# A change to a kernel

A Trainium2 kernel in raw Bass. Each change is traced through the code before it is run; then its result is given, and at the end why.

## The inputs

From the reference program:

~~~python
D_MODEL = 1024
BATCH = 1
SEQ = 256
DEPTH = 1
D_MIX = D_MODEL
LRU_WIDTH = D_MIX // 4
LRU_BLOCKS = 4
LRU_CONV = 4
LRU_C = 8.0
HG_HEADS = 4
HG_DK = 64
HG_DV = 64
HG_CHUNK = 64
ATT_HEADS = 8
ATT_HD = 64
MOBA_BLOCK = 256
MOBA_TOPK = 3
Q_BLOCK = 64
D_FF = 4 * D_MODEL
EPS = 1e-6
NEG = -1e30
TINY = 1e-30
SPLITS = (LRU_WIDTH, LRU_WIDTH,
          HG_HEADS * HG_DK, HG_HEADS * HG_DK, HG_HEADS * HG_DV, HG_HEADS * HG_DV,
          ATT_HEADS * ATT_HD, ATT_HEADS * ATT_HD, ATT_HEADS * ATT_HD)
D_IN = sum(SPLITS)
D_OUT_CAT = LRU_WIDTH + HG_HEADS * HG_DV + ATT_HEADS * ATT_HD
GLA_HEADS = 4
GLA_DK = 128
GLA_DV = 256
GLA_RANK = 16
GLA_TAU = 16.0
GLA_CHUNK = 64
GLA_QK = GLA_HEADS * GLA_DK
GLA_V = GLA_HEADS * GLA_DV
SGU_GROUPS = 8
SGU_CH = D_MODEL // SGU_GROUPS
SGU_W = SGU_GROUPS * SGU_CH
SGU_CHUNK = 128
PEER_HEADS = 8
PEER_NKEYS = 128
PEER_NEXP = PEER_NKEYS * PEER_NKEYS
PEER_DQ = 256
PEER_TOPK = 16
PEER_BLOCK = 128
IN_WIDTH = sum(IN_SIZES)
def setup_inputs(seed=0):
    out = dict(first_inputs(seed))
    for name, value in second_inputs(seed + 1).items():
        if name != "x":
            out[name + "_2"] = value
    return out
def setup_inputs(seed=0):
    import zlib
    import numpy as np
    out = dict(_drawn_inputs(seed))
    spreads = {}
    factors = {'lru_ba': 8.0,
     'lru_bx': 8.0,
     'hg_norm_w': 4.724,
     'lru_out_norm': 2.936,
     'b_ada_2': 4.011,
     'norm1_w_2': 8.0,
     'b_alpha_2': 8.0,
     'gla_norm_w_2': 8.0,
     'sgu_ln_w_2': 8.0,
     'sgu_ln_b_2': 8.0,
     'sgu_b_2': 8.0,
     'norm2_w_2': 8.0,
     'peer_w_q_2': 8.0,
     'peer_keys1_2': 8.0,
     'peer_keys2_2': 8.0,
     'peer_down_2': 8.0,
     'peer_up_2': 8.0,
     'final_norm_w_2': 2.818}
    for name, (base, spread) in spreads.items():
        noise = np.random.default_rng([zlib.crc32(name.encode()), seed]).standard_normal(out[name].shape)
        drawn = base * np.exp(spread * noise) if base else spread * noise
        out[name] = __import__('jax').numpy.asarray(drawn.astype(out[name].dtype))
    for name, factor in factors.items():
        out[name] = (out[name] * factor).astype(out[name].dtype)
    return out
~~~

## The kernel

This version passes the check below. Parts that the changes do not touch are left out, as marked.

~~~python
import concourse.bass as bass
from concourse import mybir
from concourse.alu_op_type import AluOpType as ALU
from contextlib import ExitStack
import numpy as np
F32 = mybir.dt.float32
F32R = mybir.dt.float32r
U32 = mybir.dt.uint32
BF16 = mybir.dt.bfloat16
ACT = mybir.ActivationFunctionType
AX = mybir.AxisListType
P = 128
D = 1024
T = 256
TT = T // P
# ... lines 16 to 19 left out
R = 4
N_IN_F, N_IN_M, N_WOUT, N_FFN, N_IN2_F, N_IN2_M, N_WOUT2, N_WQ, N_PEER = 16, 8, 8, 32, 8, 48, 8, 16, NEXP_ROWS
T_IN_F = 0
T_IN_M = T_IN_F + N_IN_F
T_WOUT = T_IN_M + N_IN_M
T_FFN = T_WOUT + N_WOUT
T_IN2_F = T_FFN + 2 * N_FFN
T_IN2_M = T_IN2_F + N_IN2_F
T_WOUT2 = T_IN2_M + N_IN2_M
T_WQ = T_WOUT2 + N_WOUT2
# ... lines 30 to 34 left out
GROUPS = ["mix_T", "in_M", "y_T", "wout", "mlp_T", "ffn", "in2_T", "m_sv", "m_su", "m_v", "m_r",
          "m_ga", "m_gb", "merged_T", "wout2", "wq_T", "peer"]
TRANSPOSES = ["mix_T", "y_T", "mlp_T", "in2_T", "merged_T", "wq_T"]
# ... lines 38 to 40 left out
    before = GROUPS[:GROUPS.index(group)]
    if not before or group == "peer":
        return None
    last = before[-1]
    return ("turned_xg", turn(last[:-2], 4, bank + 1)) if last in TRANSPOSES else (READ_OUT[last], bank + 1)
def acc_filled(group, bank):
    before = GROUPS[:GROUPS.index(group)]
# ... lines 48 to 50 left out
for _name, _n in [("mix", 8), ("mlp", 8), ("n1", 8), ("n2", 8), ("ygain", 8), ("bada", 32), ("c", 8),
                  ("convw", 8), ("convb", 2), ("ba", 2), ("bx", 2), ("lam", 2), ("balpha", 4), ("sgb", 8)]:
# ... lines 53 to 74 left out
    def sync(self):
        self.eng.wait_ge(self.sem, self.n)
def build(nc, x, stream, ada, cols, rows, lru_w, hgmask, causal, alibi, iota, walr, wup, sguw, keys, out):
    ctx = ExitStack()
    with ctx:
# ... lines 80 to 82 left out
        def S(name):
            if name not in sems:
                sems[name] = ctx.enter_context(nc.semaphore(name))
            return sems[name]
# ... lines 87 to 94 left out
        xs = sb("xs", [P, TT * D])
# ... lines 96 to 100 left out
        xres = xs[:, :].rearrange("p (a d) -> p a d", a=TT)
        same_t = xs[:, 640:896].rearrange("p (a t) -> p a t", a=1)
        picks = xs[:, 0:640].bitcast(BF16).rearrange("p (s t) -> p s t", s=5)
        same = xs[:, 640:896].rearrange("p (t n) -> p t n", t=4)
        oneA = xs[:, 896:1664].bitcast(BF16).rearrange("p (r s t n) -> p r s t n", r=2, s=3, t=4)
        iot = xs[:, 1664:1792]
# ... lines 107 to 122 left out
        ones = take(128)
        neghalf, sil = st[:, 48:56], st[:, 56:64]
# ... lines 125 to 127 left out
        zF = take(4096, 16, T)
        zM = take(2048, TT, D)
        y = take(2048, TT, D)
        adar = take(4096, R, 1024)
        lw = take(256, 4, 64)
        c8 = take(2)
        tiny = take(16)
        xc, la, lb_, lc, ld, gy = (take(512, 2, T) for _ in range(6))
        ri = take(1024, 4, T)
        hk, hq, hb, h1, h2 = (take(512, 2, T) for _ in range(5))
        hdec = take(1024, 2, 512)
        hQ = take(1024, 2, 512)
        hK = take(1024, 2, 512)
# ... lines 141 to 152 left out
        mv, mr, mga, mgb, msu, msv = (take(2048, TT, D) for _ in range(6))
        t1, t2, t3, tG = (take(1024, 4, T) for _ in range(4))
        adar2 = arena[:, top[0] - 4096:top[0]].rearrange("p (r n) -> p r n", r=R)
        AT = take(1536, 12, P)
        go = take(2048, TT, D)
# ... lines 158 to 164 left out
        gss, grs = take(8), take(8)
# ... lines 166 to 193 left out
        bank = [ctx.enter_context(nc.psum_tensor(f"bank{i}", [P, 512], F32)) for i in range(8)]
        def c_(name, j=None, n=1):
            a, b = COLS[name]
            return col[:, a:b] if j is None else col[:, a + j:a + j + n]
# ... lines 198 to 202 left out
        ada_full = [S(f"ada_full{s}") for s in range(R)]
        hi_done, lo_done, tile_used = S("hi_done"), S("lo_done"), S("tile_used")
        acc_ready = S("acc_ready")
        ada_used = S("ada_used")
        block = ctx.enter_context(nc.Block())
        @block.sync
        def _(sp):
            def tile(slot, row, free):
# ... lines 211 to 217 stand in the diff
                tile(n, n * P, None)
            sp.dma_start(lw.rearrange("p a b -> p (a b)"), lru_w).then_inc(S("consts1_in"), 16)
            sp.dma_start(msk.rearrange("p a b -> p (a b)").bitcast(U32), hgmask).then_inc(S("consts1_in"), 16)
# ... lines 221 to 226 stand in the diff
                        sp.wait_ge(ada_used, i * R + (a - R + u + 1))
                        sp.dma_start(adar[:, u, :], ada[bass.ds(i * (R * P) + (a + u) * P, P), :])\
                            .then_inc(ada_full[u], 16)
# ... lines 230 to 245 stand in the diff
            sp.dma_start(rw.rearrange("p a b -> p (a b)"), rows[:, 2 * D:4 * D].to_broadcast([P, 2 * D]))\
                .then_inc(S("consts2_in"), 16)
            sp.dma_start(sgw.rearrange("p a b -> p (a b)"), sguw).then_inc(S("consts2_in"), 16)
            sp.dma_start(gla_w, rows[:, D:2 * D].to_broadcast([P, D])).then_inc(S("consts2_in"), 16)
            sp.dma_start(caus, causal).then_inc(S("consts2_in"), 16)
            with sp.Fori(0, (T_IN2_M + 40 - T_IN2_F - 8) // R) as i:
                for u in range(R):
                    tile(u, i * (R * P) + (T_IN2_F + 8 + u) * P, i * R + (T_IN2_F + 8 - R + u + 1))
# ... lines 254 to 266 stand in the diff
            sp.dma_start(x_spill, xs[:, :]).then_inc(S("spilled"), 16)
            sp.wait_ge(S("ada_out"), 12)
            sp.dma_start(g_spill, gate2).then_inc(S("spilled"), 16)
# ... lines 270 to 273 left out
            with sp.Fori(0, (T_UP + HALF - T_WQ) // R) as i:
                for u in range(R):
                    tile(u, i * (R * P) + (T_WQ + 8 + u) * P, i * R + (T_WQ + 8 - R + u + 1))
            sp.wait_ge(S("weighted"), 2 + N_PEER)
            sp.dma_start(xs[:, :], x_spill).then_inc(S("last_in"), 16)
# ... lines 279 to 281 left out
            with sp.Fori(0, (T_END - T_UP - HALF - 8) // R) as i:
# ... lines 283 to 289 left out
        def _(pool):
# ... lines 291 to 294 left out
            def los(a, b):
                with pool.Fori(0, (b - a) // R) as i:
# ... lines 297 to 299 left out
            def rstd(sem, count, src, dst, n, scale, done):
                pool.wait_ge(sem, count)
                own(nc.gpsimd.tensor_scalar(dst, src, scale, EPS, ALU.mult, ALU.add))
                own.sync()
                nc.gpsimd.tensor_tensor(dst, dst, neghalf[:, 0:n], ALU.pow).then_inc(done, 1)
# ... lines 305 to 310 stand in the diff
            for n in range(R):
                lo(n, n + 1)
# ... lines 313 to 316 left out
            los(T_WOUT + R, T_FFN + R)
            rstd(S("squares"), squared("mlp"), s_(SS["mlp"]), rs("mlp"), 2, 1.0 / D, S("roots"))
            los(T_FFN + R, T_IN2_F + R)
            rstd(S("squares"), squared("fin"), s_(SS["fin"]), rs("fin"), 2, 1.0 / D, S("roots"))
            rstd(S("squares"), squared("in2"), s_(SS["n1"]), rs("n1"), 2, 1.0 / D, S("roots"))
            los(T_IN2_F + R, T_IN2_M + 16 + R)
            rstd(S("squares"), squared("sgv"), s_(SS["sgv"]), rs("sgv"), 2, 1.0 / D, S("roots"))
            los(T_IN2_M + 16 + R, T_IN2_M + 44 + R)
            rstd(S("gla_ss"), 8, gss, grs, 8, 1.0 / 256, S("roots"))
            los(T_IN2_M + 44 + R, T_WOUT2 + R)
            los(T_WOUT2 + R, T_WQ + R)
            rstd(S("squares"), squared("wq"), s_(SS["n2"]), rs("n2"), 2, 1.0 / D, S("roots"))
            los(T_WQ + R, T_END)
            rstd(S("squares"), squared("last"), s_(SS["last"]), rs("last"), 2, 1.0 / D, S("roots"))
        @block.scalar
        def _(act):
# ... lines 333 to 337 left out
            def his(a, b):
                with act.Fori(0, (b - a) // R) as i:
# ... lines 340 to 345 left out
            def upper(name):
                for b in range(4):
# ... lines 348 to 355 stand in the diff
            upper("mix")
            act.wait_ge(S("col_in"), 16)
            nc.scalar.activation(sil, c_("c"), ACT.Sigmoid).then_inc(S("sil_sig"), 1)
            act.wait_ge(S("lam_abs"), 1)
            nc.scalar.activation(tiny[:, 0:2], tiny[:, 0:2], ACT.Exp, scale=-1.0).then_inc(S("lam_exp"), 1)
            his(R, T_WOUT + R)
            act.wait_ge(S("in_f"), 16)
            nc.scalar.activation(hk, zF[:, 6:8, :], ACT.Sigmoid, scale=-1.0).then_inc(S("hk_done"), 1)
            nc.scalar.activation(hq, zF[:, 4:6, :], ACT.Sigmoid).then_inc(S("hq_sig"), 1)
# ... lines 365 to 368 left out
            act.wait_ge(S("lru_gates"), 1)
            for c in range(2):
                nc.scalar.activation(ri[:, c, :], bank[4][:, c * T:(c + 1) * T], ACT.Sigmoid, bias=c_("ba", c))
            for c in range(2):
                last = nc.scalar.activation(ri[:, 2 + c, :], bank[5][:, c * T:(c + 1) * T], ACT.Sigmoid,
                                            bias=c_("bx", c))
            last.then_inc(S("ri_done"), 1)
            for k, src in enumerate((h1, h2)):
# ... lines 377 to 380 left out
            def level_dec(l):
                act.wait_ge(S("h_diff"), l + 1)
                if l == 7:
                    nc.scalar.activation(hdec[:, 1, 0:256], hdec[:, 1, 0:256], ACT.Exp, scale=-1.0)
                    nc.scalar.activation(hdec[:, 1, 256:512].rearrange("p (c t) -> p c t", c=2), hb[:, :, P:T],
# ... lines 386 to 419 left out
            his(T_WOUT + R, T_FFN + R)
            for tt in range(TT):
                act.wait_ge(S("x1_done"), 2 * tt + 2)
                sums(xres[:, tt, :], tt, D, xn, s_(SS["mlp"]), S("squares"))
# ... lines 424 to 429 left out
            def units(base, count, func, name):
# ... lines 431 to 438 left out
                with act.Fori(0, (count - 2) // 2) as j:
# ... lines 440 to 444 left out
            units(T_FFN, N_FFN, ACT.Relu, "ffn")
            for tt in range(TT):
                act.wait_ge(S("x2_done"), 2 * tt + 2)
                sums(xres[:, tt, :], tt, D, xn, s_(SS["fin"]), S("squares"))
            act.wait_ge(S("squares"), squared("fin"))
            for tt in range(TT):
                act.wait_ge(S("fin_done"), tt + 1)
                sums(xres[:, tt, :], tt, D, xn, s_(SS["n1"]), S("squares"))
# ... lines 453 to 463 left out
            his(T_IN2_F + R, T_IN2_M + 8 + R)
            read_out("m_sv", T_IN2_M + 8, msv, ACT.Gelu, st[:, 2 * SS["sgs"]:2 * SS["sgs"] + 4])
# ... lines 466 to 469 left out
            his(T_IN2_M + 8 + R, T_IN2_M + 16 + R)
            read_out("m_su", T_IN2_M + 16, msu, ACT.Gelu)
# ... lines 472 to 475 left out
            his(T_IN2_M + 16 + R, T_IN2_M + 24 + R)
# ... lines 477 to 482 left out
            his(T_IN2_M + 24 + R, T_IN2_M + 32 + R)
            act.wait_ge(S("r_out"), 4)
            nc.scalar.activation(xn, mr, ACT.Sigmoid).then_inc(S("r_sig"), 1)
            his(T_IN2_M + 32 + R, T_IN2_M + 40 + R)
            read_out("m_ga", T_IN2_M + 40, mga, ACT.Sigmoid)
# ... lines 488 to 494 left out
            his(T_IN2_M + 40 + R, T_IN2_M + 48 + R)
            read_out("m_gb", T_IN2_M + 48, mgb, ACT.Sigmoid)
            upper("merged")
            his(T_WOUT2 + R, T_WQ + R)
            for tt in range(TT):
                act.wait_ge(S("x3_done"), 2 * tt + 2)
                sums(xres[:, tt, :], tt, D, xn, s_(SS["n2"]), S("squares"))
            upper("wq")
            his(T_WQ + R, T_PEER + R)
# ... lines 504 to 512 left out
            with act.Fori(0, EXP_AT // R) as i:
# ... lines 514 to 517 left out
            with act.Fori(0, (HALF - EXP_AT) // R) as i:
# ... lines 519 to 521 left out
            with act.Fori(0, HALF // R) as i:
# ... lines 523 to 536 left out
            with act.Fori(0, HALF // R - 1) as i:
# ... lines 538 to 540 left out
            with act.Fori(0, HALF // R - 1) as i:
# ... lines 542 to 545 left out
            for tt in range(TT):
                act.wait_ge(S("x4_done"), 2 * tt + 2)
                sums(xres[:, tt, :], tt, D, fin_o, s_(SS["last"]), S("squares"))
        @block.tensor
        def _(pe):
            def f_tile(slot, count, dst, turned=None):
                pe.wait_ge(lo_done, count)
                for k in range(KC):
                    if turned and k % 2 == 0:
                        pe.wait_ge(S("turned_lo"), turn(turned, 4, k // 2 + 1))
# ... lines 556 to 560 left out
            def m_tile(slot, count, ah, al, group=None, start=False, final=False):
                pe.wait_ge(lo_done, count)
                start = start or group is not None
                for b in range(4):
                    tt, half = b // 2, b % 2
                    cs = slice(half * 512, (half + 1) * 512)
                    ts = slice(tt * P, (tt + 1) * P)
# ... lines 568 to 570 left out
                    nc.tensor.matmul(bank[b][:, :], ah[:, ts], whi[:, slot, cs], start=start, stop=False)
                    nc.tensor.matmul(bank[b][:, :], ah[:, ts], wlo[:, slot, cs], start=False, stop=False)
                    last = nc.tensor.matmul(bank[b][:, :], al[:, ts], whi[:, slot, cs], start=False, stop=final)
# ... lines 574 to 577 left out
            def m_group(a, group, turned=None):
                for k in range(KC):
                    if turned and k % 2 == 0:
                        pe.wait_ge(S("turned_lo"), turn(turned, 4, k // 2 + 1))
# ... lines 582 to 598 left out
            for n in range(2, R):
                pe.wait_ge(S("in_f"), n - 1)
                f_tile(n, n + 1, bank[4 + n % 2][:, 0:T])
            with pe.Fori(0, N_IN_F // R - 1) as i:
                for u in range(R):
# ... lines 604 to 623 stand in the diff
                    for j in range(2):
                        k = 2 * m + j
                        last = nc.tensor.matmul(bank[6 + g % 2][:, :], sil[:, k:k + 1].to_broadcast([P, P]),
                                                ring[:, n % R, j * 512:(j + 1) * 512],
                                                start=(k == 0), stop=(k == KC - 1))
                    last.then_inc(ada_used, 1)
                ada_at[0] += count
            def a_scores(h):
                ps = slice(64 * (h % 2), 64 * (h % 2) + 64)
                if h:
                    pe.wait_ge(S("a_max"), h)
                q_, k_ = zF[ps, 8 + h // 2, :], zF[ps, 12 + h // 2, :]
# ... lines 636 to 646 left out
            def a_values(h):
                pe.wait_ge(S("a_pT"), h + 1)
                v_ = slice(512 + 64 * h, 512 + 64 * h + 64)
                o_ = slice(64 * h, 64 * h + 64)
# ... lines 651 to 654 left out
            def level_scores(l):
                pe.wait_ge(S("h_qk"), l + 1)
# ... lines 657 to 660 left out
                if l == 8:
                    for c in range(2):
                        for odd in range(2):
                            ps = slice(64 * odd, 64 * odd + 64)
                            cs = slice(c * P, (c + 1) * P)
                            last = nc.tensor.matmul(bank[4 + odd][:, cs], hdec[ps, 1, 0:256][:, cs],
                                                    hdec[ps, 1, 256:512][:, cs], start=True, stop=True)
# ... lines 668 to 670 left out
                src_k, src_q = (hK[:, (l - 1) % 2, :], hQ[:, (l - 1) % 2, :]) if l else \
                    (hk.rearrange("p a b -> p (a b)"), hq.rearrange("p a b -> p (a b)"))
                for n in range(4):
                    tt, c = n // 2, n % 2
                    for odd in range(2):
                        ps = slice(64 * odd, 64 * odd + 64)
                        cs = slice(c * T + tt * P, c * T + (tt + 1) * P)
                        last = nc.tensor.matmul(bank[4 + odd][:, n * P:(n + 1) * P], src_k[ps, cs],
                                                src_q[ps, cs], start=True, stop=True)
                        if n == 3:
                            last.then_inc(S("h_sc"), 1)
# ... lines 682 to 692 stand in the diff
                        a_scores(l + 2)
                    a_values(l)
            pe.wait_ge(S("lru_h"), 1)
            for tt in range(TT):
                for c in range(2):
                    last = nc.tensor.transpose(bank[3][:, tt * T + c * P:tt * T + (c + 1) * P],
                                               xc[:, c, tt * P:(tt + 1) * P], ident[:, :])
            last.then_inc(S("lru_tr"), 1)
            pe.wait_ge(S("h_acc"), 18)
            for tt in range(TT):
                for h in range(4):
                    dst = bank[5][:, tt * T + h * 64:tt * T + (h + 1) * 64]
                    last = nc.tensor.matmul(dst, att[:, 4 * (h % 2) + 2 * tt + h // 2, :], zM[:, tt, h * 64:(h + 1) * 64],
                                            start=True, stop=(tt == 0))
                    if tt:
# ... lines 708 to 714 stand in the diff
            ada_tiles(4)
            transposes("mlp_T", "mlp", xn)
            ada_tiles(4)
            def pairs(base, count, group, name, name_of_turn):
# ... lines 719 to 724 left out
                with pe.Fori(0, (count - 2) // 2) as j:
# ... lines 726 to 731 left out
            pairs(T_FFN, N_FFN, "ffn", "ffn", "mlp")
            ada_tiles(8)
            transposes("in2_T", "in2", xn)
            ada_tiles(4)
            for n in range(2):
                f_tile((T_IN2_F + n) % R, T_IN2_F + n + 1, bank[4 + n][:, 0:T], None if n else "in2")
# ... lines 738 to 744 stand in the diff
                                        stop=(k == KC - 1))
            last.then_inc(S("alr"), 1)
            m_group(T_IN2_M, "m_sv")
# ... lines 748 to 752 left out
            m_group(T_IN2_M + 8, "m_su")
            m_group(T_IN2_M + 16, "m_v")
# ... lines 755 to 762 left out
            m_group(T_IN2_M + 24, "m_r")
# ... lines 764 to 774 left out
            m_group(T_IN2_M + 32, "m_ga")
            pe.wait_ge(S("g_at"), 3)
            for tt in range(TT):
                for h in range(4):
# ... lines 779 to 781 left out
                    if tt:
                        last = nc.tensor.matmul(dst, AT[:, 8 + h, :], mv[:, 0, h * T:(h + 1) * T],
# ... lines 784 to 789 stand in the diff
            ada_tiles(4)
            transposes("wq_T", "wq", xn)
            for n in range(2):
                f_tile((T_WQ + n) % R, T_WQ + n + 1, bank[4 + n][:, 0:T], None if n else "wq")
            for n in range(2, R):
                pe.wait_ge(S("pq_out"), n - 1)
                f_tile((T_WQ + n) % R, T_WQ + n + 1, bank[4 + n % 2][:, 0:T])
            with pe.Fori(0, N_WQ // R - 1) as i:
                for u in range(R):
                    pe.wait_ge(S("pq_out"), i * R + (R + u - 1))
                    f_tile(u, i * R + (T_WQ + R + u + 1), bank[4 + u % 2][:, 0:T])
# ... lines 801 to 827 left out
            with pe.Fori(0, HALF // R - 1) as i:
# ... lines 829 to 836 left out
            with pe.Fori(0, HALF // R) as i:
# ... lines 838 to 847 left out
            with pe.Fori(0, HALF // R - 1) as i:
# ... lines 849 to 851 left out
            with pe.Fori(0, HALF // R - 1) as i:
# ... lines 853 to 857 left out
        def _(v):
            own = Steps(v, S("dve_steps"))
            tst, tsc, ttt, stt = nc.vector.tensor_tensor, nc.vector.tensor_scalar, nc.vector.tensor_tensor, \
# ... lines 861 to 864 left out
            def scaled(name, key):
                v.wait_ge(S("roots"), rooted(name))
                for tt in range(TT):
                    tsc(xn[:, tt, :], xres[:, tt, :], rs(key, tt), None, ALU.mult).then_inc(S("unturned"), 1)
            def turned(group, name, gains, shifts=None):
                def lower_part(b):
                    v.wait_ge(S("turned_hi"), turn(name, 4, b + 1))
                    ttt(xl[:, 2 * b:2 * b + 2, :], xg[:, 2 * b:2 * b + 2, :],
                        xh[:, 2 * b:2 * b + 2, :].bitcast(F32), ALU.subtract).then_inc(S("turned_lo"), 1)
                for b in range(4):
                    v.wait_ge(acc_ready, acc_filled(group, b))
                    for j in range(2):
                        k = 2 * b + j
                        src = bank[b][:, j * T:(j + 1) * T]
                        if gains is None:
                            ins = nc.vector.tensor_copy(xg[:, k, :], src)
                        elif shifts is None:
                            ins = tsc(xg[:, k, :], src, gains[:, k:k + 1], None, ALU.mult)
                        else:
                            ins = tsc(xg[:, k, :], src, gains[:, k:k + 1], shifts[:, k:k + 1], ALU.mult, ALU.add)
                        if j:
                            ins.then_inc(S("turned_xg"), 1)
                    if b:
                        lower_part(b - 1)
                lower_part(3)
            def ada_group(g):
                v.wait_ge(ada_used, 4 * (g + 1))
                if g >= 8:
                    v.wait_ge(S("gate1_b" if g < 10 else "gate2_b"), 16)
                    dst = (gate1 if g < 10 else gate2)[:, (g % 2) * 512:(g % 2 + 1) * 512]
                    ttt(dst, bank[6 + g % 2][:, :], dst, ALU.add).then_inc(S("ada_out"), 1)
                    return
                own.sync()
                diag = gate2[:, 0:512].rearrange("p (a b) -> p a b", a=4)
                ttt(diag, bank[6 + g % 2][:, :].rearrange("p (a b) -> p a b", a=4),
                    ident[:, :].unsqueeze(1).to_broadcast([P, 4, P]), ALU.mult).then_inc(S("ada_out"), 1)
                v.wait_ge(S("ada_out"), g + 1)
                own(nc.vector.tensor_reduce(mod[:, 4 * g:4 * g + 4], diag, AX.X, ALU.add)); own.sync()
                last = ttt(mod[:, 4 * g:4 * g + 4], mod[:, 4 * g:4 * g + 4], c_("bada", 4 * g, 4), ALU.add)
                last.then_inc(S("mod_done"), 1) if g == 7 else own(last)
# ... lines 905 to 908 left out
                    v.wait_ge(tile_used, tiles_end)
            v.wait_ge(S("col_in"), 16)
# ... lines 911 to 932 stand in the diff
                        v.wait_ge(tile_used, i * 2 + (a + u + 1))
                        d_ = dst[:, bass.ds(i * 2 + (j0 + u), 1), :]
                        src = bank[4 + u][:, 0:T].unsqueeze(1)
                        if scale is None:
# ... lines 937 to 945 stand in the diff
                    .then_inc(S("in_m"), 1)
            v.wait_ge(S("in_f"), 16)
            for c in range(2):
                own(tsc(xc[:, c, :], zF[:, c, :], c_("convw", 4 * c + 3), c_("convb", c), ALU.mult, ALU.add))
            for j in (2, 1, 0):
                own.sync()
                for c in range(2):
                    last = stt(xc[:, c, 3 - j:T], zF[:, c, 0:T - 3 + j], c_("convw", 4 * c + j),
                               xc[:, c, 3 - j:T], ALU.mult, ALU.add)
                    if j:
                        own(last)
            last.then_inc(S("xc_done"), 1)
            own(ttt(gy, zF[:, 2:4, :], zF[:, 2:4, :], ALU.mult)); own.sync()
            own(tsc(gy, gy, 0.044715, 1.0, ALU.mult, ALU.add)); own.sync()
            ttt(gy, gy, zF[:, 2:4, :], ALU.mult).then_inc(S("gy_arg"), 1)
            f_ = zF[:, 6:8, :]
            stt(h1, f_, -1.0, f_, ALU.mult, ALU.max).then_inc(S("hf_abs"), 1)
            v.wait_ge(S("hq_sig"), 1)
            own(ttt(hq, hq, zF[:, 4:6, :], ALU.mult))
# ... lines 965 to 967 left out
            own(ttt(gy, zF[:, 2:4, :], ld, ALU.mult))
            v.wait_ge(S("hf_ln"), 1)
            own(stt(h1, f_, 0.0, h1, ALU.min, ALU.subtract)); own.sync()
            own(tsc(hb, h1, LOG_TINY, None, ALU.subtract)); own.sync()
            stt(h2, hb, -1.0, hb, ALU.mult, ALU.max).then_inc(S("hf_abs"), 1)
# ... lines 973 to 987 stand in the diff
                h = LEVELS[l]
                if l >= 2:
                    v.wait_ge(S("h_qk"), l)
# ... lines 991 to 993 left out
            def level_qk(l):
# ... lines 995 to 999 left out
                d_, k_, q_, K_, Q_ = (t_.rearrange(sh, two=2, h=h) for t_ in
                                      (hdec[:, l % 2, :], kf, qf, hK[:, l % 2, :], hQ[:, l % 2, :]))
                ttt(K_[:, :, 0, :], k_[:, :, 0, :], d_[:, :, 0, :], ALU.mult)
                ttt(Q_[:, :, 1, :], q_[:, :, 1, :], d_[:, :, 1, :], ALU.mult).then_inc(S("h_qk"), 1)
# ... lines 1004 to 1016 left out
            def a_soft(h):
# ... lines 1018 to 1020 left out
                own(stt(sc[:, h % 2, :], ali, 2.0 ** -(h + 1), bank[3][:, 0:384], ALU.mult, ALU.add))
# ... lines 1022 to 1025 left out
                tsc(nmx[:, 2 * h:2 * h + 2], nmx[:, 2 * h:2 * h + 2], -1.0, None, ALU.mult).then_inc(S("a_max"), 1)
# ... lines 1027 to 1034 left out
            ada_group(0)
            for l in range(8):
                if l < 7:
                    level_qk(l)
                else:
# ... lines 1040 to 1042 left out
                    ttt(x_[:, 1], x_[:, 1], hq[:, :, P:T], ALU.mult).then_inc(S("h_qk"), 1)
                if l + 2 < 7:
                    level_diff(l + 2)
                if l == 5:
                    v.wait_ge(S("h_qk"), 7)
                    ttt(hdec[:, 1, 0:256].rearrange("p (c t) -> p c t", c=2), hb[:, :, 0:P],
                        hb[:, :, P - 1:P].to_broadcast([P, 2, P]), ALU.subtract).then_inc(S("h_diff"), 1)
# ... lines 1050 to 1053 left out
                if l == 0:
                    v.wait_ge(S("ri_done"), 1)
                    for c in range(2):
                        last = tsc(la[:, c, :], ri[:, c, :], c8[:, c:c + 1], None, ALU.mult)
                    last.then_inc(S("la_done"), 1)
                if l == 3:
                    v.wait_ge(S("a_done"), 1)
                    own(ttt(la, lb_, lb_, ALU.mult)); own.sync()
                    own(ttt(ld, ri[:, 2:4, :], xc, ALU.mult))
                    stt(lc, la, 1.0, lc, ALU.add, ALU.mult).then_inc(S("lru_m2"), 1)
                if l == 5:
                    v.wait_ge(S("lru_sqrt"), 1)
                    own(ttt(ld, ld, lc, ALU.mult)); own.sync()
                    for c in range(2):
# ... lines 1068 to 1074 stand in the diff
                nc.vector.tensor_copy(attx[:, 2 * odd:2 * odd + 2, :],
                                      bank[4 + odd][:, 0:T].rearrange("p (a b) -> p a b", a=2))\
                    .then_inc(S("h_acc"), 1)
            v.wait_ge(S("a_exp"), 8)
            own(nc.vector.reciprocal(prs, psm))
# ... lines 1080 to 1092 left out
            own(ttt(h1, y[:, :, 256:512], y[:, :, 256:512], ALU.mult)); own.sync()
            nc.vector.tensor_reduce(hss, h1.rearrange("p a (h e) -> p (a h) e", h=4), AX.X, ALU.add)\
                .then_inc(S("hg_ss"), 1)
            v.wait_ge(S("roots"), rooted("lru"))
            for tt in range(TT):
                own(tsc(y[:, tt, 0:256], y[:, tt, 0:256], rs("lru", tt), None, ALU.mult))
# ... lines 1099 to 1102 left out
                own(ttt(yv, yv, hrs[:, 4 * tt:4 * tt + 4].unsqueeze(2).to_broadcast([P, 4, 64]), ALU.mult))
            own.sync()
            own(ttt(y[:, :, 256:512], y[:, :, 256:512], sg, ALU.mult)); own.sync()
# ... lines 1106 to 1114 stand in the diff
                    xv = xres[:, b // 2, (b % 2) * 512:(b % 2 + 1) * 512]
                    ttt(xv, xv, bank[b][:, :], ALU.add).then_inc(S(done), 1)
# ... lines 1117 to 1124 stand in the diff
                    v.wait_ge(tile_used, used)
                nc.vector.tensor_copy(uh[:, slot, :], ua[:, slot, :]).then_inc(S(name + "_uh"), 1)
                v.wait_ge(S(name + "_uh"), n)
                ttt(ul[:, slot, :], ua[:, slot, :], uh[:, slot, :].bitcast(F32), ALU.subtract)\
                    .then_inc(S(name + "_lo"), 1)
            def hidden(base, count, name, gate):
# ... lines 1131 to 1134 left out
                with v.Fori(0, (count - 2) // 2) as j:
# ... lines 1136 to 1139 left out
            hidden(T_FFN, N_FFN, "ffn", lambda s_, i: ttt(ua[:, s_, :], ua[:, s_, :], ua[:, s_, :], ALU.mult))
            add_to_x("ffn", T_IN2_F, "x2_done")
            v.wait_ge(S("roots"), rooted("fin"))
            v.wait_ge(S("consts1_in"), 64)
            for tt in range(TT):
                stt(xres[:, tt, :], xres[:, tt, :], rs("fin", tt), tmp, ALU.mult, ALU.mult).then_inc(S("fin_done"), 1)
            own(stt(gain[:, 0:8], mod[:, 8:16], 1.0, c_("n1"), ALU.add, ALU.mult))
            own.sync()
# ... lines 1148 to 1154 stand in the diff
            with v.Fori(0, 2) as i:
                for u in range(2):
                    v.wait_ge(tile_used, i * 2 + (T_IN2_F + u + 1))
                    tsc(qk[:, bass.ds(i * 2 + u, 1), :], bank[4 + u][:, 0:T].unsqueeze(1), 128 ** -0.5, None,
                        ALU.mult).then_inc(S("qk_out"), 1)
            chunks(T_IN2_F + 4, 4, qk, 4, S("qk_out"))
# ... lines 1161 to 1168 left out
            for h in range(4):
                own(tsc(t2[:, h, :], bank[6 + h // 2][:, (h % 2) * T:(h % 2 + 1) * T], c_("balpha", h), None, ALU.add))
            own.sync()
            stt(t1, t2, -1.0, t2, ALU.mult, ALU.max).then_inc(S("z_abs"), 1)
            v.wait_ge(S("sv_out"), 4)
            sums = st[:, 2 * SS["sgs"]:2 * SS["sgs"] + 4].rearrange("p (a b) -> p a b", a=2)
            own(ttt(s_(SS["sgm"]).unsqueeze(2), sums[:, :, 0:1], sums[:, :, 1:2], ALU.add)); own.sync()
            tsc(s_(SS["sgm"]), s_(SS["sgm"]), -1.0 / D, None, ALU.mult).then_inc(S("sg_mean"), 1)
# ... lines 1177 to 1180 left out
            for tt in range(TT):
                own(tsc(msv[:, tt, :], msv[:, tt, :], s_(SS["sgm"])[:, tt:tt + 1], rs("sgv", tt), ALU.add, ALU.mult))
                own.sync()
                own(ttt(msv[:, tt, :], msv[:, tt, :], rw[:, 0, :], ALU.mult)); own.sync()
                ttt(msv[:, tt, :], msv[:, tt, :], rw[:, 1, :], ALU.add).then_inc(S("sv_done"), 1)
            v.wait_ge(S("z_ln"), 1)
            own(stt(t2, t2, 0.0, t1, ALU.min, ALU.subtract)); own.sync()
            for h in range(4):
                for tt in range(TT):
                    ts = slice(tt * P, (tt + 1) * P)
                    own(nc.vector.tensor_tensor_scan(tG[:, h, ts], ones, t2[:, h, ts], 0.0, ALU.mult, ALU.add))
# ... lines 1192 to 1194 left out
            read_out("m_v", T_IN2_M + 24, mv, "v_out")
# ... lines 1196 to 1203 left out
            for tt in range(TT):
                for g in range(8):
                    if g % 4 == 0:
                        v.wait_ge(S("sgu_mm"), 2 * tt + g // 4 + 1)
                    cs = slice(g * P, (g + 1) * P)
                    last = stt(msu[:, tt, cs], bank[4 + 2 * tt + g // 4][:, (g % 4) * P:(g % 4 + 1) * P],
                               c_("sgb", g), msu[:, tt, cs], ALU.add, ALU.mult)
                    if g % 4 == 3:
                        last.then_inc(S("sgu_done"), 1)
            read_out("m_r", T_IN2_M + 32, mr, "r_out")
# ... lines 1214 to 1221 left out
            ttt(mr, mr, xn, ALU.mult).then_inc(S("r_gated"), 1)
            v.wait_ge(S("r_gated"), 1)
            own(ttt(mr, mr, gla_w.unsqueeze(1).to_broadcast([P, TT, D]), ALU.mult)); own.sync()
            v.wait_ge(S("ga_out"), 4)
            own(ttt(mr, mr, mga, ALU.mult)); own.sync()
            v.wait_ge(S("roots"), rooted("gla"))
# ... lines 1228 to 1236 stand in the diff
                v.wait_ge(S("gb_out"), b + 1)
# ... lines 1238 to 1243 stand in the diff
                filled("wout2", b, T_WQ)
                own(ttt(msv[:, b // 2, (b % 2) * 512:(b % 2 + 1) * 512], bank[b][:, :],
                        gate1[:, (b % 2) * 512:(b % 2 + 1) * 512], ALU.mult))
                own.sync()
                xv = xres[:, b // 2, (b % 2) * 512:(b % 2 + 1) * 512]
                ttt(xv, xv, msv[:, b // 2, (b % 2) * 512:(b % 2 + 1) * 512], ALU.add).then_inc(S("x3_done"), 1)
            scaled("wq", "n2")
            turned("wq_T", "wq", gain[:, 8:16], mod[:, 16:24])
            ada_group(11)
            chunks(T_WQ, 16, pq, 0, S("pq_out"))
# ... lines 1254 to 1277 left out
            own(tsc(i1, i1, 128.0, None, ALU.mult)); own.sync()
            for a1, a2, dst in ((v1, v2, cand), (i1, i2, cidx)):
                for a in range(8):
                    n = 16 // (a + 1)
                    at = PAIRS.index((a, 0))
                    own(ttt(dst[:, :, at:at + n], a1[:, :, a:a + 1].to_broadcast([P, 16, n]), a2[:, :, 0:n], ALU.add))
                at = PAIRS.index((8, 0))
                own(ttt(dst[:, :, at:at + 8], a1[:, :, 8:16], a2[:, :, 0:1].to_broadcast([P, 16, 8]), ALU.add))
# ... lines 1286 to 1291 left out
            for tt in range(TT):
                ls = slice(8 * tt, 8 * tt + 8)
# ... lines 1294 to 1302 left out
                own(nc.vector.tensor_reduce(tid[:, ls, :].rearrange("p a b -> p (a b)"), eqs, AX.X, ALU.add))
                own.sync()
            own(nc.vector.tensor_copy(tiu.bitcast(U32), tid)); own.sync()
            own(tsc(tp.bitcast(U32), tiu.bitcast(U32), 7, None, ALU.logical_shift_right))
            own(tsc(tiu.bitcast(U32), tiu.bitcast(U32), 127, None, ALU.bitwise_and)); own.sync()
# ... lines 1308 to 1310 left out
            own(nc.vector.tensor_reduce(tsm, tg, AX.X, ALU.add)); own.sync()
            own(nc.vector.reciprocal(trs, tsm)); own.sync()
# ... lines 1313 to 1322 left out
            def tokens(q, i):
                return slice(4 * q, 4 * q + 4) if i is None else bass.ds(i * 16 + 4 * q, 4)
            def onehots(half, q, i):
# ... lines 1326 to 1328 left out
                ts, slot = tokens(q, i), q % 2
                if half or q or i is not None:
                    v.wait_ge(S("onehot"), k)
                bc = lambda s_, n: picks[:, s_, ts].unsqueeze(2).to_broadcast([P, 4, n])
# ... lines 1333 to 1336 left out
                ttt(oneA[:, slot], same.unsqueeze(1).to_broadcast([P, 3, 4, HALF]),
                    picks[:, 2:5, ts].unsqueeze(3).to_broadcast([P, 3, 4, HALF]), ALU.mult).then_inc(S("onehot"), 1)
# ... lines 1339 to 1349 left out
            for half in range(2):
# ... lines 1351 to 1362 left out
                with v.Fori(0, HALF // R - 1) as i:
# ... lines 1364 to 1369 left out
            with v.Fori(0, HALF // R) as i:
# ... lines 1371 to 1374 left out
            for b in range(4):
                filled("peer", b, T_END)
                cs = slice((b % 2) * 512, (b % 2 + 1) * 512)
                own(ttt(fin_t[:, b // 2, cs], bank[b][:, :], fin_g[:, cs], ALU.mult)); own.sync()
                ttt(xres[:, b // 2, cs], xres[:, b // 2, cs], fin_t[:, b // 2, cs], ALU.add)\
# ... lines 1380 to 1382 left out
            for tt in range(TT):
                stt(fin_o[:, tt, :], xres[:, tt, :], rs("last", tt), fin_w, ALU.mult, ALU.mult)\
# ... lines 1385 to 1456 left out
~~~

## The check

Each version is built for the chip and then run in the instruction-level simulator with its race detector on. The run must end, and the outputs must be finite and agree with the reference within bounds. A version can fail by a data race, a semaphore race, a deadlock, NaN or inf, wrong values, a read of memory that it has not written, or a refusal by the build. The simulator fills memory that was never written with NaN and refuses most reads of bytes that still belong to an earlier tile.

## Change 1, to the kernel above

~~~diff
--- before.py
+++ after.py
@@ -211,7 +211,8 @@
                 if free is not None:
                     sp.wait_ge(lo_done, free)
                 sp.dma_start(raw[:, slot, :], stream[bass.ds(row, P), :]).then_inc(raw_full[slot], 16)
-            sp.dma_start(xs[:, :], x).then_inc(S("x_in"), 16)
+            for tt in range(TT):
+                sp.dma_start(xres[:, tt, :], x[:, tt * D:(tt + 1) * D]).then_inc(S(f"x_in{tt}"), 16)
             sp.dma_start(col[:, :], cols).then_inc(S("col_in"), 16)
             sp.dma_start(ident[:, :], iota[:, P:2 * P]).then_inc(S("ident_in"), 16)
             for n in range(R):
@@ -221,6 +222,8 @@
             sp.dma_start(tmp, rows[:, 0:D].to_broadcast([P, D])).then_inc(S("consts1_in"), 16)
             sp.dma_start(ali, alibi).then_inc(S("consts1_in"), 16)
             sp.dma_start(gate1, rows[:, 5 * D:6 * D].to_broadcast([P, D])).then_inc(S("gate1_b"), 16)
+            for n in range(R):
+                sp.dma_start(adar[:, n, :], ada[n * P:(n + 1) * P, :]).then_inc(ada_full[n], 16)
             def ada_loads(a, b):
                 with sp.Fori(0, (b - a) // R) as i:
                     for u in range(R):
@@ -230,16 +233,18 @@
             with sp.Fori(0, (T_FFN - R) // R) as i:
                 for u in range(R):
                     tile(u, i * (R * P) + (R + u) * P, i * R + (u + 1))
-            for n in range(R):
-                sp.dma_start(adar[:, n, :], ada[n * P:(n + 1) * P, :]).then_inc(ada_full[n], 16)
-            ada_loads(R, 24)
+            ada_loads(R, 20)
             for n in range(T_FFN, T_FFN + 8):
                 tile(n % R, n * P, n - R + 1)
-            ada_loads(24, 32)
-            with sp.Fori(0, (T_IN2_F - T_FFN) // R) as i:
+            ada_loads(20, 28)
+            with sp.Fori(0, (T_IN2_F - T_FFN) // R - 1) as i:
                 for u in range(R):
                     tile(u, i * (R * P) + (T_FFN + 8 + u) * P, i * R + (T_FFN + 8 - R + u + 1))
-            ada_loads(32, 40)
+            for n in range(T_IN2_F + 4, T_IN2_F + 7):
+                tile(n % R, n * P, n - R + 1)
+            ada_loads(28, 32)
+            tile((T_IN2_F + 7) % R, (T_IN2_F + 7) * P, T_IN2_F + 7 - R + 1)
+            ada_loads(32, 36)
             sp.wait_ge(S("fin_done"), 2)
             sp.dma_start(wal.rearrange("p a b -> p (a b)"), walr).then_inc(S("consts2_in"), 16)
             sp.dma_start(wupt, wup).then_inc(S("consts2_in"), 16)
@@ -254,13 +259,17 @@
             sp.wait_ge(S("mod_done"), 1)
             sp.dma_start(gate2, rows[:, 6 * D:7 * D].to_broadcast([P, D])).then_inc(S("gate2_b"), 16)
             sp.wait_ge(S("g_sc"), 3)
-            for n in range(40, 44):
-                sp.dma_start(adar2[:, n % R, :], ada[n * P:(n + 1) * P, :]).then_inc(ada_full[n % R], 16)
-            for n in range(T_IN2_M + 40, T_WQ):
+            def ada2_loads(a):
+                for n in range(a, a + R):
+                    if n >= 40:
+                        sp.wait_ge(ada_used, n - R + 1)
+                    sp.dma_start(adar2[:, n % R, :], ada[n * P:(n + 1) * P, :]).then_inc(ada_full[n % R], 16)
+            ada2_loads(36)
+            for n in range(T_IN2_M + 40, T_WOUT2 + 7):
                 tile(n % R, n * P, n - R + 1)
-            for n in range(44, 48):
-                sp.wait_ge(ada_used, n - R + 1)
-                sp.dma_start(adar2[:, n % R, :], ada[n * P:(n + 1) * P, :]).then_inc(ada_full[n % R], 16)
+            ada2_loads(40)
+            tile((T_WOUT2 + 7) % R, (T_WOUT2 + 7) * P, T_WOUT2 + 7 - R + 1)
+            ada2_loads(44)
             for n in range(T_WQ, T_WQ + 8):
                 tile(n % R, n * P, n - R + 1)
             sp.wait_ge(S("unturned"), turn("wq", 2, 2))
@@ -305,6 +314,9 @@
             def rs(name):
                 return st[:, 2 * (RS_AT + SS[name]):2 * (RS_AT + SS[name]) + 2]
             own(nc.gpsimd.memset(neghalf, -0.5))
+            own(nc.gpsimd.memset(hQ[:, :, :].rearrange("p a b -> p (a b)"), 0.0))
+            own(nc.gpsimd.memset(hK[:, :, :].rearrange("p a b -> p (a b)"), 0.0))
+            own.sync()
             nc.gpsimd.memset(ones, 1.0).then_inc(S("ones_set"), 1)
             own.sync()
             rstd(S("squares"), squared("mix"), s_(SS["mix"]), rs("mix"), 2, 1.0 / D, S("roots"))
@@ -348,8 +360,8 @@
                     act.wait_ge(S("turned_xg"), turn(name, 4, b + 1))
                     nc.scalar.activation(xh[:, 2 * b:2 * b + 2, :], xg[:, 2 * b:2 * b + 2, :], ACT.Copy)\
                         .then_inc(S("turned_hi"), 1)
-            act.wait_ge(S("x_in"), 16)
-            for tt in range(TT):
+            for tt in range(TT):
+                act.wait_ge(S(f"x_in{tt}"), 16)
                 sums(xres[:, tt, :], tt, D, xn, s_(SS["mix"]), S("squares"))
             for n in range(R):
                 hi(n, 0, None)
@@ -604,20 +616,11 @@
                     pe.wait_ge(S("in_f"), i * R + (R + u - 1))
                     f_tile(u, i * R + (R + u + 1), bank[4 + u % 2][:, 0:T])
             m_group(T_IN_M, "in_M")
-            pe.wait_ge(S("consts1_in"), 64)
-            pe.wait_ge(S("xc_done"), 1)
-            for g in range(2):
-                for c in range(2):
-                    for b in range(2):
-                        ps = slice(64 * b, 64 * b + 64)
-                        last = nc.tensor.matmul(bank[4 + g][ps, c * T:(c + 1) * T], lw[ps, 2 * g + c, :],
-                                                xc[ps, c, :], start=True, stop=True)
-            last.then_inc(S("lru_gates"), 1)
             ada_at = [0]
             def ada_tiles(count):
                 for n in range(ada_at[0], ada_at[0] + count):
                     g, m = n // 4, n % 4
-                    ring = adar if n < 40 else adar2
+                    ring = adar if n < 36 else adar2
                     pe.wait_ge(ada_full[n % R], 16 * (n // R + 1))
                     if m == 0 and g >= 2:
                         pe.wait_ge(S("ada_out"), g - 1)
@@ -682,11 +685,21 @@
             pe.wait_ge(S("in_m"), 4)
             a_scores(0)
             pe.wait_ge(S("sil_done"), 1)
-            ada_tiles(4)
+            ada_tiles(2)
+            pe.wait_ge(S("consts1_in"), 64)
+            pe.wait_ge(S("xc_done"), 1)
+            for g in range(2):
+                for c in range(2):
+                    for b in range(2):
+                        ps = slice(64 * b, 64 * b + 64)
+                        last = nc.tensor.matmul(bank[4 + g][ps, c * T:(c + 1) * T], lw[ps, 2 * g + c, :],
+                                                xc[ps, c, :], start=True, stop=True)
+            last.then_inc(S("lru_gates"), 1)
+            ada_tiles(5)
             a_scores(1)
             for l in range(9):
                 level_scores(l)
-                ada_tiles(1)
+                ada_tiles(1 if l % 2 else 0)
                 if l < 8:
                     a_turn(l)
                     if l + 2 < 8:
@@ -708,7 +721,7 @@
                         last = nc.tensor.matmul(dst, attx[:, 2 * (h % 2) + h // 2, :], zM[:, 0, h * 64:(h + 1) * 64],
                                                 start=False, stop=True)
             last.then_inc(S("h_o"), 1)
-            ada_tiles(16 - ada_at[0])
+            ada_tiles(12 - ada_at[0])
             transposes("y_T", "y", y)
             ada_tiles(4)
             m_group(T_WOUT, "wout", "y")
@@ -738,7 +751,7 @@
             for n in range(2, N_IN2_F):
                 pe.wait_ge(S("qk_out"), n - 1)
                 f_tile((T_IN2_F + n) % R, T_IN2_F + n + 1, bank[4 + n % 2][:, 0:T])
-            pe.wait_ge(S("ada_out"), 10)
+            pe.wait_ge(S("ada_out"), 9)
             pe.wait_ge(S("consts2_in"), 96)
             for k in range(KC):
                 last = nc.tensor.matmul(bank[6][0:16, 0:T], wal[:, k, :], xg[:, k, :], start=(k == 0),
@@ -784,6 +797,8 @@
                                                 start=False, stop=True)
             last.then_inc(S("gla_o"), 1)
             m_group(T_IN2_M + 40, "m_gb")
+            pe.wait_ge(S("go_done"), 1)
+            ada_tiles(4)
             transposes("merged_T", "merged", go)
             ada_tiles(4)
             m_group(T_WOUT2, "wout2", "merged")
@@ -911,22 +926,6 @@
             stt(tiny[:, 0:2], c_("lam"), -1.0, c_("lam"), ALU.mult, ALU.max).then_inc(S("lam_abs"), 1)
             scaled("mix", "mix")
             turned("mix_T", "mix", c_("mix"))
-            v.wait_ge(S("lam_exp"), 1)
-            z, s, s2, acc, m = (tiny[:, 2 * j:2 * j + 2] for j in range(5))
-            own(tsc(s2, z, 2.0, None, ALU.add)); own.sync()
-            own(nc.vector.reciprocal(s2, s2)); own.sync()
-            own(ttt(s, z, s2, ALU.mult)); own.sync()
-            own(ttt(s2, s, s, ALU.mult)); own.sync()
-            own(nc.vector.memset(acc, 1.0 / 17)); own.sync()
-            for n in (15, 13, 11, 9, 7, 5, 3, 1):
-                own(ttt(acc, acc, s2, ALU.mult)); own.sync()
-                own(tsc(acc, acc, 1.0 / n, None, ALU.add)); own.sync()
-            own(ttt(acc, acc, s, ALU.mult))
-            own(tsc(m, c_("lam"), -1.0, 0.0, ALU.mult, ALU.max)); own.sync()
-            own(stt(acc, acc, 2.0, m, ALU.mult, ALU.add)); own.sync()
-            own(tsc(c8, acc, -8.0, None, ALU.mult))
-            v.wait_ge(S("sil_sig"), 1)
-            ttt(sil, sil, c_("c"), ALU.mult).then_inc(S("sil_done"), 1)
             def chunks(a, n, dst, j0, done, scale=None):
                 with v.Fori(0, n // 2) as i:
                     for u in range(2):
@@ -937,9 +936,29 @@
                             nc.vector.tensor_copy(d_, src).then_inc(done, 1)
                         else:
                             tsc(d_, src, scale, None, ALU.mult).then_inc(done, 1)
-            chunks(T_IN_F, 8, zF, 0, S("in_f"))
+            z, s, s2, acc, m = (tiny[:, 2 * j:2 * j + 2] for j in range(5))
+            def series(terms):
+                for n in terms:
+                    own(ttt(acc, acc, s2, ALU.mult)); own.sync()
+                    own(tsc(acc, acc, 1.0 / n, None, ALU.add)); own.sync()
+            chunks(T_IN_F, 4, zF, 0, S("in_f"))
+            v.wait_ge(S("lam_exp"), 1)
+            own(tsc(s2, z, 2.0, None, ALU.add)); own.sync()
+            own(nc.vector.reciprocal(s2, s2)); own.sync()
+            own(ttt(s, z, s2, ALU.mult)); own.sync()
+            own(ttt(s2, s, s, ALU.mult)); own.sync()
+            own(nc.vector.memset(acc, 1.0 / 17)); own.sync()
+            chunks(T_IN_F + 4, 4, zF, 4, S("in_f"))
+            series((15, 13, 11, 9))
             chunks(T_IN_F + 8, 4, zF, 8, S("in_f"), 0.125)
+            series((7, 5, 3, 1))
             chunks(T_IN_F + 12, 4, zF, 12, S("in_f"))
+            own(ttt(acc, acc, s, ALU.mult))
+            own(tsc(m, c_("lam"), -1.0, 0.0, ALU.mult, ALU.max)); own.sync()
+            own(stt(acc, acc, 2.0, m, ALU.mult, ALU.add)); own.sync()
+            own(tsc(c8, acc, -8.0, None, ALU.mult))
+            v.wait_ge(S("sil_sig"), 1)
+            ttt(sil, sil, c_("c"), ALU.mult).then_inc(S("sil_done"), 1)
             for b in range(4):
                 filled("in_M", b, T_WOUT)
                 nc.vector.tensor_copy(zM[:, b // 2, (b % 2) * 512:(b % 2 + 1) * 512], bank[b][:, :])\
@@ -973,15 +992,13 @@
             v.wait_ge(S("hf_ln"), 2)
             own(stt(h1, h1, LOG_TINY, h2, ALU.max, ALU.add)); own.sync()
             v.wait_ge(S("ones_set"), 1)
+            v.wait_ge(S("hk_done"), 1)
             for c in range(2):
                 for tt in range(TT):
                     ts = slice(tt * P, (tt + 1) * P)
-                    own(nc.vector.tensor_tensor_scan(hb[:, c, ts], ones, h1[:, c, ts], 0.0, ALU.mult, ALU.add))
-            own(nc.vector.memset(hQ[:, :, :].rearrange("p a b -> p (a b)"), 0.0))
-            v.wait_ge(S("hk_done"), 1)
-            nc.vector.memset(hK[:, :, :].rearrange("p a b -> p (a b)"), 0.0).then_inc(S("h_qk"), 1)
+                    last = nc.vector.tensor_tensor_scan(hb[:, c, ts], ones, h1[:, c, ts], 0.0, ALU.mult, ALU.add)
+            last.then_inc(S("h_qk"), 1)
             v.wait_ge(S("h_qk"), 1)
-            own.sync()
             v.wait_ge(S("consts1_in"), 64)
             kf, qf, bf = (t_.rearrange("p a b -> p (a b)") for t_ in (hk, hq, hb))
             def level_diff(l):
@@ -1068,7 +1085,7 @@
                         own(nc.vector.tensor_tensor_scan(la[:, c, :], lb_[:, c, :], ld[:, c, :], 0.0, ALU.mult, ALU.add))
                     own.sync()
                     ttt(xc, la, gy, ALU.mult).then_inc(S("lru_h"), 1)
-                if l == 4:
+                if l == 2:
                     ada_group(1)
             for odd in range(2):
                 v.wait_ge(S("h_sc"), 17 + odd)
@@ -1106,9 +1123,8 @@
             for tt in range(TT):
                 tsc(y[:, tt, 512:1024], y[:, tt, 512:1024], rs("att", tt), None, ALU.mult).then_inc(S("unturned"), 1)
             ada_group(2)
+            turned("y_T", "y", c_("ygain"))
             ada_group(3)
-            turned("y_T", "y", c_("ygain"))
-            ada_group(4)
             def add_to_x(group, tiles_end, done):
                 for b in range(4):
                     filled(group, b, tiles_end)
@@ -1117,8 +1133,8 @@
             add_to_x("wout", T_FFN, "x1_done")
             scaled("mlp", "mlp")
             turned("mlp_T", "mlp", c_("mlp"))
+            ada_group(4)
             ada_group(5)
-            ada_group(6)
             def split_units(slot, name, n, used):
                 v.wait_ge(S(name + "_gated"), n)
                 if used is not None:
@@ -1148,7 +1164,7 @@
             v.wait_ge(S("fin_done"), 2)
             scaled("in2", "n1")
             turned("in2_T", "in2", gain[:, 0:8], mod[:, 0:8])
-            for g in (7, 8, 9):
+            for g in (6, 7, 8):
                 ada_group(g)
             v.wait_ge(S("mod_done"), 1)
             own(stt(gain[:, 8:16], mod[:, 24:32], 1.0, c_("n2"), ALU.add, ALU.mult))
@@ -1228,9 +1244,10 @@
             for tt in range(TT):
                 for h in range(4):
                     n = 4 * tt + h
-                    own(stt(go[:, tt, h * T:(h + 1) * T], bank[4 + 2 * tt + h // 2][:, (h % 2) * T:(h % 2 + 1) * T],
-                            grs[:, n:n + 1], mr[:, tt, h * T:(h + 1) * T], ALU.mult, ALU.mult))
-            own.sync()
+                    last = stt(go[:, tt, h * T:(h + 1) * T], bank[4 + 2 * tt + h // 2][:, (h % 2) * T:(h % 2 + 1) * T],
+                               grs[:, n:n + 1], mr[:, tt, h * T:(h + 1) * T], ALU.mult, ALU.mult)
+            last.then_inc(S("go_done"), 1)
+            v.wait_ge(S("go_done"), 1)
             v.wait_ge(S("sgu_done"), 4)
             for b in range(4):
                 tt, cs = b // 2, slice((b % 2) * 512, (b % 2 + 1) * 512)
@@ -1238,6 +1255,7 @@
                 own(ttt(msu[:, tt, cs], msu[:, tt, cs], mgb[:, tt, cs], ALU.mult)); own.sync()
                 last = ttt(go[:, tt, cs], go[:, tt, cs], msu[:, tt, cs], ALU.add)
                 last.then_inc(S("unturned"), 1) if b % 2 else own(last)
+            ada_group(9)
             turned("merged_T", "merged", None)
             ada_group(10)
             for b in range(4):
~~~

### Trace

1. Hunks in order.
   - SP: x arrives as two DMAs, on `x_in0` and `x_in1`. The ada 0..3 loads move ahead of the tile loop. The ada loads are re-split as 4–19, 20–27, 28–31, 32–35, with 36–47 in `adar2`.
   - Pool: zeroes hQ and hK before `ones_set`.
   - ACT: waits for x per half.
   - PE: the `lru_gates` matmuls move after two ada tiles. Ada counts change, the ring boundary becomes 36, the `ada_out` wait becomes 9, and a `go_done` wait plus four tiles precede the merged transposes.
   - DVE: the series for `c8` is interleaved with `chunks`. The hQ/hK memsets go and `h_qk` rides on the last scan. Ada groups shift, and `go_done` replaces an `own.sync()`.

2. x halves. `xres[:, tt, :]` is columns tt*1024..+1024 of xs, and the source slice matches. ACT waits `x_in0` before half 0 and `x_in1` before half 1. DVE's `scaled("mix")` waits `roots`, which follows `squares` from both halves. Each semaphore gets one increment of 16. Any other waiter on `x_in` would sit in lines left out; none is printed.

3. Constants: T_IN_M=16, T_WOUT=24, T_FFN=32, T_IN2_F=96, T_IN2_M=104, T_WOUT2=152, T_WQ=160.
   SP tile order:
   - 0–3, then 4–31 (7 trips), then ada 4–19.
   - 32–39, then ada 20–27.
   - 40–99 (15 trips) and 100–102, then ada 28–31.
   - 103, then ada 32–35.
   - 104–143, then ada 36–39.
   - 144–158, ada 40–43, 159, ada 44–47, 160–167.

   Every tile and every ada row appears once. Slot 103%4=3 is right.

4. PE ada order: 2 (0,1), 5 (2–6), one at l=1,3,5,7 (7–10), `12 - 11` = 1 (11). After the y transposes come 12–15, after wout 16–19, after mlp 20–23, after ffn 24–31, after in2 32–35, after m_gb 36–39, after merged 40–43, after wout2 44–47. The total is 48, and the `n < 36` ring matches SP's switch at 36.

5. Can SP and PE wait on each other? Load n waits `ada_used` n-3, for loads 4–35 and 40–47.
   - Loads 4–6 are needed before `a_scores(1)`. SP must first pass tile 31, which waits lo_done 28; that needs tile_used about 24, reached by in_M, earlier on PE.
   - Loads 16–19 wait ada_used 13–16, given by tiles 12–15 ahead of wout. Wout's tiles 24–31 are already loaded.
   - Load 20 waits 17 and follows tile 39 (lo_done 36), which Pool's `los(T_WOUT + R, T_FFN + R)` gives before the mlp root.
   - Loads 28–31 wait 25–28, given by PE's 24–27. Tile 102 ahead of them waits lo_done 99, within `los(T_FFN + R, T_IN2_F + R)`.
   - Load 40 waits 37 and follows tile 158 (lo_done 155). Pool's `los(T_IN2_M + 44 + R, T_WOUT2 + R)` reaches 156 once m_gb has used its tiles.
   - Tile 159 is issued before loads 44–47, which wait 41–44, so wout2 has it.

   No cycle among these.

6. PE against DVE through `ada_out` (`g - 1` at m==0).
   - g=2 begins at l=3 and needs group 0, handled before DVE's loop.
   - g=3 needs 2: group 1 sits at DVE l==2 and needs ada_used 8, which PE reaches at l=1. Formerly DVE l==4 needed PE l=3, so the one-level lag is the same. The a_* bodies are partly left out.
   - g=4 needs 3, from group 2 before `turned("y_T")`. g=5 needs 4, from group 3 after it. g=6 and g=7 need 5 and 6, from groups 4 and 5 after mlp. g=8 needs 7, from group 6 after `turned("in2_T")`, whose transposes PE has already issued. Wait 9 is met by group 8. g=9 needs 8. g=10 needs 9. g=11 needs 10, from group 9.

   This closes.

7. Moved gates: does ACT stall a chain PE needs? ACT waits `lru_gates` before the Ln work that gives `hf_ln`. PE before the gates needs `in_m` 4, `sil_done`, ada rows 0–1, consts and `xc_done`. DVE raises in_m, sil_done and xc_done before its `hf_ln` wait, so the chain moves. Banks 4 and 5 are then rewritten by level 0 only after `h_qk` 1. DVE raises that after `hf_ln` 2, which ACT raises after its `ri` reads of those banks. The two open ada groups lie in banks 6 and 7, so no `first_mm` there meets banks 4/5.

8. Early adar load: does any buffer share its bytes? zF, zM, y and adar are separate takes of one layout. xg and xn are used while adar is live in the old order too (y_T, mlp), so they cannot overlap it. For `consts2_in`, the old code loaded wal with ada 36–39 pending in all four slots; 32–35 now stand in the same place.

9. hQ/hK zeroes. Pool writes them, `own.sync()` waits, and only then does the ones memset raise `ones_set`. DVE waits `ones_set` before the scans and before level_qk, so the zeroes are ordered to DVE and, through `h_qk`, to PE. A GpSimd memset of SBUF is legal. hb: the last scan carries `h_qk`. VectorE is strict FIFO, so `v.wait_ge(S("h_qk"), 1)` covers all four scans. The total remains one increment at that place.

10. Series. `tiny[:, 0:2]` is awaited by `lam_exp`, which ACT raises without needing any chunk. `acc` is set to 1/17 and synced, and the terms 15..9 then 7..1 keep their order, each synced. Chunks 0–3 and 4–7 write zF 0–7 with waits a+u+1, equal to the old eight. `c8` is owned, and the conv's `own.sync()` precedes its use at l==0.

11. `go_done`. The eight stt read banks 4–7; PE waits `go_done` before ada group 9 writes bank 7. Is the operand mr synced? `own(ttt(mr, mr, mga, ALU.mult)); own.sync()` stands before. Could PE waiting there block DVE? go needs ga_out and the gla root. Pool gets to that root after lo of tile 151, which needs only part of m_gb. m_gb precedes the wait, so no cycle.

12. Group 9 writes gate1[:, 512:1024] with `ada_out`, and DVE reads it at wout2 b=1. Formerly PE's wait for 10 ordered this. Who orders it now? PE's wait for 10 comes after wout2, so it does not help. In `turned("merged_T")`, though, DVE raises `turned_xg` after the group 9 write, ACT answers with `turned_hi`, and DVE waits for that in `lower_part`. DVE has therefore waited on an event later than the write in its FIFO. This closes.

13. `adar2` spans t1..tG. Loads 36–39 wait `g_sc` 3 as 40–43 did, and each slot there is new. Load 32's count on `ada_full[0]` was consumed before PE could raise g_sc, so counts do not mix. mod columns: 8:16 come from groups 2 and 3, done by y; 24:32 come from groups 6 and 7, then `mod_done`. gate2 is reloaded only after that, and diag is no longer used.

14. Forecast: no fault found. The riskiest new access is DVE's read of gate1's second half, closed by `v.wait_ge(S("turned_hi"), turn(name, 4, b + 1))`. The remaining doubt lies in the left-out a_* and read_out lines. A pass is expected.

Verdict before the run: it passes the check (chance of passing: 85 in 100).

### Result

The version passed the check.

## Why change 1 passed

A near version failed with a semaphore race:

~~~text
SemaphoreRace: Activation (I-829) waits for semaphore $113 x_in >= 16, which can be met by SP (I-52) (incremented it to 16) and also by SP (I-53) (incremented it to 32): on hardware the wait may pass after either.
~~~

From that version to this one:

~~~diff
--- before.py
+++ after.py
@@ -213,5 +213,5 @@
                 sp.dma_start(raw[:, slot, :], stream[bass.ds(row, P), :]).then_inc(raw_full[slot], 16)
             for tt in range(TT):
-                sp.dma_start(xres[:, tt, :], x[:, tt * D:(tt + 1) * D]).then_inc(S("x_in"), 16)
+                sp.dma_start(xres[:, tt, :], x[:, tt * D:(tt + 1) * D]).then_inc(S(f"x_in{tt}"), 16)
             sp.dma_start(col[:, :], cols).then_inc(S("col_in"), 16)
             sp.dma_start(ident[:, :], iota[:, P:2 * P]).then_inc(S("ident_in"), 16)
@@ -362,5 +362,5 @@
                         .then_inc(S("turned_hi"), 1)
             for tt in range(TT):
-                act.wait_ge(S("x_in"), 16 * (tt + 1))
+                act.wait_ge(S(f"x_in{tt}"), 16)
                 sums(xres[:, tt, :], tt, D, xn, s_(SS["mix"]), S("squares"))
             for n in range(R):
@@ -993,11 +993,11 @@
             own(stt(h1, h1, LOG_TINY, h2, ALU.max, ALU.add)); own.sync()
             v.wait_ge(S("ones_set"), 1)
+            v.wait_ge(S("hk_done"), 1)
             for c in range(2):
                 for tt in range(TT):
                     ts = slice(tt * P, (tt + 1) * P)
-                    own(nc.vector.tensor_tensor_scan(hb[:, c, ts], ones, h1[:, c, ts], 0.0, ALU.mult, ALU.add))
-            own.sync()
-            v.wait_ge(S("hk_done"), 1)
-            v.nop().then_inc(S("h_qk"), 1)
+                    last = nc.vector.tensor_tensor_scan(hb[:, c, ts], ones, h1[:, c, ts], 0.0, ALU.mult, ALU.add)
+            last.then_inc(S("h_qk"), 1)
+            v.wait_ge(S("h_qk"), 1)
             v.wait_ge(S("consts1_in"), 64)
             kf, qf, bf = (t_.rearrange("p a b -> p (a b)") for t_ in (hk, hq, hb))
~~~

The change splits the load of `xs` into two DMAs and lets ACT start on half 0 before half 1 lands. It breaks most easily where a count must tell the two apart. The near version used one semaphore: both DMAs incremented `x_in` by 16, and ACT waited `16 * (tt + 1)`. The message says ACT's wait for `x_in >= 16` can be met by SP I-52 or by SP I-53. Nothing orders the two transfers, so 16 need not mean half 0.

The lines that differ and bear on this give each half its own semaphore: `.then_inc(S(f"x_in{tt}"), 16)` and `act.wait_ge(S(f"x_in{tt}"), 16)`. Each then has a single increment, so only half tt can meet the wait.

The rule comes from the message, and the Trainium skill's DMA page states the hardware side: a DMA's engines each add 1 as they finish, so two DMAs in flight on one semaphore can reach 16 together with neither fully landed. It advises one semaphore per in-flight slot. By that page the near version could also read stale bytes on a chip; not run there. The version before change 1 had a single DMA into `x_in`, so no ambiguity existed.

The trace in hindsight. The forecast was right. Step 2 decided it: "Each semaphore gets one increment of 16" is the property whose absence failed the near version, though step 14 named gate1's second half as the riskiest access.

Step 7 is false at "The two open ada groups lie in banks 6 and 7". At the gates PE has issued two ada tiles, 0 and 1, so only group 0 is open, in bank 6; group 1 starts with tile 4, after the gates. Banks 4 and 5 remain untouched by ada either way.

Steps 2, 6 and 8 leaned in part on left-out lines: other `x_in` waiters, the a_* bodies, the buffer layout. The pass settles these doubts for the simulator.

To carry over. When one DMA is split so that a consumer can start on the first part, check that each part in flight has its own completion semaphore; rising thresholds on a shared one do not identify which transfer landed, unless the later part's increment is ordered after the wait for the earlier part or after the earlier part's increment.
